# A change to a kernel

A Trainium2 kernel in raw Bass. Each change is traced through the code before it is run; then its result is given, and at the end why.

## The inputs

From the reference program:

~~~python
D_MODEL = 1024
BATCH = 1
SEQ = 256
DEPTH = 2
D_MIX = D_MODEL
W_GROUP = D_MIX // 4
HEAD_DIM = 64
ROT_DIM = HEAD_DIM // 4
ROPE_THETA = 500000.0
Q_BLOCK = 128
EPS = 1e-6
DSA_HEADS = W_GROUP // HEAD_DIM
IDX_HEADS = 8
IDX_DIM = 32
IDX_ROT = IDX_DIM // 4
DSA_TOPK = 256
NSA_HEADS = W_GROUP // HEAD_DIM
CMP_LEN = 32
CMP_STRIDE = 16
SLC_BLOCK = 64
SLC_TOPN = 16
WINDOW = 512
CONV_WIDTH = 3
POOL_GROUPS = 4
POOL_WINDOWS = (2, 4, 8, 16)
POOL_CH = W_GROUP // POOL_GROUPS
D_IN = sum(w for _, w in IN_SPLITS)
take_rows = jax.vmap(lambda a, i: a[i])
GRID_W = 64
CTX_LEN = 256
D_FF = 2816
GLA_HEADS = 4
GLA_DK = 64
GLA_DV = 128
GLA_QK = GLA_HEADS * GLA_DK
GLA_V = GLA_HEADS * GLA_DV
GLA_RANK = 16
GLA_TAU = 16.0
GLA_CHUNK = 64
MLA_HEADS = 4
MLA_D_NOPE = 128
MLA_D_ROPE = 64
MLA_D_V = 128
MLA_D_CQ = 384
MLA_D_CKV = 128
MLA_SCALE = (MLA_D_NOPE + MLA_D_ROPE) ** -0.5
NA_HEADS = 16
NA_HEAD_DIM = 64
NA_KH = 8
NA_KW = 16
ROPE_BASE = 10000.0
N_EVEN = (DEPTH + 1) // 2
def setup_inputs(seed=0):
    out = dict(first_inputs(seed))
    for name, value in second_inputs(seed + 1).items():
        if name != "x":
            out[name + "_2"] = value
    return out
def setup_inputs(seed=0):
    import zlib
    import numpy as np
    out = dict(_drawn_inputs(seed))
    spreads = {}
    factors = {'pe_cmp': 8.0,
     'gla_wg2_b_2': 2.948,
     'gla_norm_g_2': 8.0,
     'mla_q_norm_g_2': 8.0,
     'mla_kv_norm_g_2': 8.0,
     'na_rpb_2': 5.028}
    for name, (base, spread) in spreads.items():
        noise = np.random.default_rng([zlib.crc32(name.encode()), seed]).standard_normal(out[name].shape)
        drawn = base * np.exp(spread * noise) if base else spread * noise
        out[name] = __import__('jax').numpy.asarray(drawn.astype(out[name].dtype))
    for name, factor in factors.items():
        out[name] = (out[name] * factor).astype(out[name].dtype)
    return out
~~~

## The kernel

This version passes the check below. Parts that the changes do not touch are left out, as marked.

~~~python
from contextlib import ExitStack
import numpy as np
import concourse.bass as bass
from concourse import mybir
F32 = mybir.dt.float32
F32R = mybir.dt.float32r
ALU = mybir.AluOpType
ACT = mybir.ActivationFunctionType
AX = mybir.AxisListType.X
P = 128
D = 1024
KT = D // P
T = 256
DEPTH = 2
EPS = 1e-6
HD = 64
# ... lines 17 to 20 left out
NCMP = (T - 32) // 16 + 1
GC = 64
MLA_SCALE = 192.0 ** -0.5
NEG = -1e30
FLOOR = 1e29
# ... lines 26 to 31 stand in the diff
ADA_N = 36
def layer_plan():
    plan, a = [], 0
# ... lines 35 to 47 stand in the diff
    assert a == ADA_N
    return plan + [("out", k) for k in range(4)], after
PLAN, UNIT_ADA = layer_plan()
def stage_table():
    runs = []
    for l in range(DEPTH):
        runs.append((f"layer{l}", len(PLAN), SLAB))
    for l in range(DEPTH):
        for f in (1, 2):
# ... lines 57 to 63 left out
RUNS = stage_table()
START, SIZE, KIND = {}, [], []
# ... lines 66 to 72 left out
NSLABS = len(SIZE)
WHOLE = ("ada", "cmp")
def splitter(b):
    return None if KIND[b] in WHOLE else "dve"
def before(test):
    return np.concatenate([[0], np.cumsum([test(b) for b in range(NSLABS)])]).tolist()
FIRST_LEN = START["ffi100"]
# ... lines 80 to 85 stand in the diff
        at[name] = (o, n)
        o += n
    return at, o
CONST, CONST_N = columns([("ident", P), ("ones", P), ("permA", P), ("permI", P), ("permM", P), ("pairsum", GROUP)])
C1, C1_N = columns([("ropeA", 2 * T), ("ropeI", 2 * T), ("ropeC", 32), ("tri", T), ("cmpm", 32), ("invc", 2 * T)])
C2, C2_N = columns([("ropeM", 2 * T), ("gmask", 2 * GC), ("reset", 2 * T)])
VEC, VEC_N = columns([("norm", DEPTH * KT), ("fnorm", KT), ("conv", DEPTH * 6), ("pscale", DEPTH * 2), ("pe", DEPTH * 32),
                      ("adab", DEPTH * 72), ("c", 2 * KT), ("bg", 4), ("gnorm", 1), ("qnorm", 3), ("kvnorm", 1)])
SML, SML_N = columns([("poolw", DEPTH * 2 * P), ("wg2", 2 * P)])
class Idx:
    def __init__(self, base, reg=None):
        self.base, self.reg = base, reg
    def __add__(self, n):
# ... lines 99 to 105 stand in the diff
    @property
    def par(self):
        return self.d % 2
    def count(self, per_group, at_zero):
        return at_zero if self.reg is None else self.reg * per_group + at_zero
def build(nc, a):
    ctx = ExitStack()
    sems = {}
    def sig(name):
        if name not in sems:
            sems[name] = ctx.enter_context(nc.semaphore(name))
        return sems[name]
    with ctx:
        base = [(nc.sbuf_base + 63) // 64 * 64]
        limit = nc.sbuf_usable_end
        def fixed(name, shape, dt=F32):
            n = int(np.prod(shape[1:])) * 4
            t = nc.alloc_sbuf_tensor_at(name, shape, dt, offset=base[0])
            base[0] += (n + 31) // 32 * 32
            return t
        raw_at = base[0]
# ... lines 127 to 135 stand in the diff
        mod = fixed("mod", [P, DEPTH, 9, KT, 2])
        tiny = fixed("tiny", [P, 144])
        tiny2 = fixed("tiny2", [P, T])
# ... lines 139 to 152 left out
        def vcol(name, i, n=1):
            o, _ = VEC[name]
            return vec[:, o + i:o + i + n]
# ... lines 156 to 161 stand in the diff
        consts_in, acts_in = sig("consts_in"), sig("acts_in")
        out_stored = sig("out_stored")
        dve_step, act_step = sig("dve_step"), sig("act_step")
        b1 = phase([("CZ", [P, KT, 64]), ("TR", [P, 512]), ("c1", [P, C1_N]), ("MIX", [P, 8, T]), ("SM", [P, 2, 4, T]),
                    ("QK", [P, 7, T]), ("QI", [P, 3, T]), ("PT", [P, 2, 2, 512]), ("AB", [P, P + T]), ("CC", [P, 2, T]), ("CX", [P, 2, T]), ("CB", [P, 2, T]),
                    ("DU", [P, 2, 16 + T]), ("SG", [P, 8, T]), ("VT", [P, 2, T]), ("VW", [P, 2, 148]),
                    ("KC", [P, 2, 16]), ("VC", [16, P]), ("UP", [P, 2, 2 + T]), ("W2", [P, 2, 16 + T])])
# ... lines 169 to 184 left out
        def runs_of(eng, name, step):
            s0, n = START[name], dict((r[0], r[1]) for r in RUNS)[name]
# ... lines 187 to 193 left out
        def width(i, after):
            turns = 1
            if i.reg is not None:
                turns = next(turns_of(name) for name, n, _ in RUNS if START[name] <= i.base < START[name] + n)
            return max([SIZE[n] for n in range(i.base + after, i.base + after + 4 * turns, 4) if n < NSLABS], default=0)
        def high(i):
            return wh[:, i.slot if i.base < FIRST_LEN else i.base % 2, :]
# ... lines 201 to 207 stand in the diff
        def split_lo(eng, i, n, who="dve"):
            eng.wait_ge(hi_done, i.count(4, HI[i.base] + 1))
# ... lines 210 to 218 stand in the diff
                split_hi(act, i + n, width(i, n))
        def dve_ahead(dve, i):
            n = next_split(i)
            if n and splitter(i.base + n) == "dve":
                split_lo(dve, i + n, width(i, n))
        def wait_split(pe, i):
            who = splitter(i.base)
            pe.wait_ge(lo_done[who], i.count(4, LO[who][i.base] + 1))
        def slab_begin(pe, i):
            wait_split(pe, i)
            if i.d >= 2:
                pe.wait_ge(drained[i.par], i.count(2, i.d // 2))
        def product(pe, out, i, tiles, rows=slice(0, P), ready=None):
            hi, rest_ = high(i), low(i)
# ... lines 233 to 239 left out
        def dense(pe, i, chunks, kts, xhi, xlo, c0, c1_, ready=None):
# ... lines 241 to 245 left out
            m.then_inc(slab_used, 1)
        def token_major(pe, i, ntok, n, xhi, xlo, kts, krow=0):
# ... lines 248 to 254 left out
            m.then_inc(slab_used, 1)
        def dense_one(pe, i, chunks=2, ready=None):
# ... lines 257 to 260 left out
            m.then_inc(slab_used, 1)
        def bank(i):
            return PS[:, i.par, :].rearrange("p (c t) -> p c t", c=2)
# ... lines 264 to 268 left out
            def after(self, ins):
                self.n += 1
                ins.then_inc(self.sem, 1)
                self.eng.wait_ge(self.sem, self.n)
# ... lines 273 to 284 left out
        def bc(ap, n):
            return ap.unsqueeze(1).broadcast_to([ap.shape[0], n, ap.shape[1]])
        def bl(ap, n):
            return ap.unsqueeze(len(ap.shape)).broadcast_to(list(ap.shape) + [n])
        UNITS = [("S", 0), ("W", 0), ("C", 0), ("A", 0), ("S", 1), ("W", 1), ("C", 1), ("A", 1)]
        UN = len(UNITS)
# ... lines 291 to 298 stand in the diff
            return NCMP if kind == "C" else P * (blk + 1)
        names = """xl_written mix_rest x_chunk v_done cz_zero tr_ready mod_cols mod_read late_in ctx_in kc_raw conv_done
                    sq_ready rms_in rms_out xm_written perms_done roped blk_ready idx_scores_out idx_relu idx_used scores_out
                    soft_max exp_done p_ready pt_ready pt_copied pv_done o_taken pool_in pool_out var_ready root_done mixh_done
                    mixl_done gates_e kc_ready rms_sum sc_ready mod_final xm_hi xm_lo x_scaled gate_act h_hi h_lo ln_sq ln_in
                    ln_sum z_out z_in z_ln ge_in ge_done kq_ready kd_t kdt_done att_out att_masked u_out s_ready og_out oa_done
                    gq_sum gq_sq mg_hi mg_ready cq_sq cq_sum cq_ready cq_hi cq_lo qk2_ready rm_out c2_in c3_in fmax fsoft fexp
                    fnorm ftr fcopy fpv fhi flo qkv_ready""".split()
        on = {n: sig(n) for n in names}
# ... lines 308 to 319 stand in the diff
                if name.startswith("layer"):
                    for k in range(n):
                        load(Idx(START[name] + k), k)
                else:
                    runs_of(sp, name, load)
            sp.wait_ge(on["x_chunk"], KT * 7)
            sp.dma_start(a["out"], X[:, :, 0:T]).then_inc(out_stored, 16)
            sp.wait_ge(out_stored, 16)
        FFN_STAGES = {0: (0, 1, 0, 2 * T), 2: (0, 2, 6, 2 * T), 3: (1, 1, 0, 2 * T), 5: (1, 2, 6, T)}
# ... lines 329 to 340 left out
        def last_slabs(m):
            if m in (1, 4):
                s0 = START["eout" if m == 1 else "oout"]
                return [(Idx(s0 + n), slice(2 * n, 2 * n + 2)) for n in range(4)]
            s0 = START["ffo{1}{0}1".format(*FFN_STAGES[m])]
# ... lines 346 to 355 left out
        def act_modulate(act, m):
            if m == 0:
                act.wait_ge(on["ctx_in"], 16)
# ... lines 359 to 365 left out
            act.activation(X[:, :, 0:WIDTH[m]], X[:, :, 0:WIDTH[m]], ACT.Copy, scale=ALPHA).then_inc(on["x_scaled"], 1)
        def pool_modulate(pool, m):
            if m == 0:
                pool.wait_ge(on["ctx_in"], 16)
# ... lines 370 to 387 left out
        def last_pair(eng, i):
            for par in range(2):
                last = i.d - (i.d - par) % 2
                eng.wait_ge(drained[par], last // 2 + 1)
        def add_residual(dve, m, l, j, i, k, bank, inc):
# ... lines 393 to 400 left out
            if inc:
                mm.then_inc(drained[i.par], 1)
        def act_squares(act, m, i, chunks):
            n = WIDTH[m]
            act.wait_ge(drained[i.par], i.d // 2 + 1)
            act.activation(SQ[:, chunks, 0:n], X[:, chunks, 0:n], ACT.Square).then_inc(on["ln_sq"], 1)
        def pool_stats(pool, ch, m, slabs):
            n = WIDTH[m]
            for s, (i, chunks) in enumerate(slabs):
                for j, (src, sem, count) in enumerate(((X, drained[i.par], i.d // 2 + 1), (SQ, on["ln_sq"], SQUARES[m] + s + 1))):
                    pool.wait_ge(sem, count)
# ... lines 412 to 424 left out
        def post_norm(dve, ch, m):
# ... lines 426 to 433 left out
            dve.tensor_scalar(var, var, 0.0, EPS, ALU.max, ALU.add).then_inc(on["var_ready"], 1)
# ... lines 435 to 444 left out
        def act_ffn(act, m):
            l, f, j, n = FFN_STAGES[m]
            act_modulate(act, m)
            for half in range(2):
                def gate(i, k):
                    act_ahead(act, i)
                    act.wait_ge(slab_used, i.count(4, i.base + 1))
# ... lines 452 to 468 left out
        def dve_ffn(dve, ch, m):
            l, f, j, n = FFN_STAGES[m]
            dve.wait_ge(on["x_scaled"], m + 1)
            for half in range(2):
                h0 = hidden_before(m, half)
                def hidden(i, k):
# ... lines 475 to 477 left out
                    dve.tensor_tensor(hf, SI[:, i.par, 0:n], PS[:, 2 * i.par + 1, 0:n], ALU.mult)\
                        .then_inc(drained[i.par], 1)
                    dve.wait_ge(drained[i.par], i.count(2, i.d // 2 + 1))
# ... lines 481 to 487 left out
                    dve.tensor_tensor(hl, hf, hh.bitcast(F32), ALU.subtract).then_inc(on["h_lo"], 1)
                runs_of(dve, f"ffi{f}{l}{half}", hidden)
                def down(i, k):
                    dve_ahead(dve, i)
                    dve.wait_ge(slab_used, i.count(4, i.base + 1))
# ... lines 493 to 500 left out
        def pe_attend(pe, units, na, f0, g0, q_ap, k_ap, v_ap, pr, ptm):
# ... lines 502 to 512 left out
            def turn(u):
                k0, k1 = unit_keys(units, u)
                pe.wait_ge(on["fnorm"], f0 + u + 1)
                if u >= 2:
                    pe.wait_ge(on["fcopy"], f0 + u - 1)
                for kt in range((k1 - k0) // P):
                    mm = pe.transpose(PS[:, 2 + u % 2, kt * P:(kt + 1) * P], pr[:, u % 2, kt * P:(kt + 1) * P], ident)
                mm.then_inc(on["ftr"], 1)
# ... lines 521 to 540 left out
        def act_attend(act, units, na, f0, g0, scale, pr, ptm, chunk0):
# ... lines 542 to 549 left out
            def hi(g):
# ... lines 551 to 567 left out
        def dve_attend(dve, ch, units, na, f0, g0, scale, pr, chunk0):
# ... lines 569 to 586 left out
            def lo(g):
# ... lines 588 to 591 left out
                dve.tensor_tensor(xl[:, c, ctx_ * T:ctx_ * T + T], PS[:, 4 + g % 2, 0:T],
                                  xh[:, c, ctx_ * T:ctx_ * T + T].bitcast(F32), ALU.subtract).then_inc(on["flo"], 1)
# ... lines 594 to 607 left out
        def act_even(act, ch):
# ... lines 609 to 611 left out
            s0 = START["even"]
# ... lines 613 to 663 left out
        def pe_even(pe):
            s0 = START["even"]
            def gate_inputs(d):
                o, _ = SML["wg2"]
# ... lines 668 to 743 left out
            for k in range(4):
                i = Idx(START["ukv"] + k)
                if k < 2:
# ... lines 747 to 749 left out
                    mm.then_inc(slab_used, 1)
# ... lines 751 to 765 left out
        def dve_even(dve, ch):
            s0 = START["even"]
# ... lines 768 to 778 left out
            def gate_sums(d):
# ... lines 780 to 797 left out
                dve.tensor_tensor(g, bl(tot, GC), b, ALU.subtract).then_inc(on["ge_in"], 1)
# ... lines 799 to 807 left out
            for k in range(9):
# ... lines 809 to 822 left out
                dve.wait_ge(slab_used, i.base + 1)
# ... lines 824 to 832 left out
                mm.then_inc(drained[i.par], 1)
# ... lines 834 to 841 left out
            dve.tensor_tensor(CL, CQ[:, :, :], CH.bitcast(F32), ALU.subtract).then_inc(on["cq_lo"], 1)
# ... lines 843 to 888 left out
            for k in range(7):
                i = Idx(START["uq"] + k)
                dve_ahead(dve, i)
                dve.wait_ge(slab_used, i.base + 1)
# ... lines 893 to 901 left out
                mm.then_inc(drained[i.par], 1)
                if k == 0:
                    dve.wait_ge(on["gq_sum"], 1)
                    dve.tensor_scalar(rs, PS[:, 4:8, :], 1.0 / P, EPS, ALU.mult, ALU.add).then_inc(on["var_ready"], 1)
# ... lines 906 to 926 left out
            dve.tensor_tensor(LK[:, 1, 0:T], LK[:, 1, 0:T], rk, ALU.add).then_inc(on["qk2_ready"], 1)
# ... lines 928 to 934 left out
        def dve_out(dve, ch, m, l, name):
            dve.wait_ge(on["x_scaled"], m + 1)
            for k in range(4):
                i = Idx(START[name] + k)
                dve_ahead(dve, i)
                dve.wait_ge(slab_used, i.base + 1)
# ... lines 941 to 969 left out
        def dve_odd(dve, ch):
            for k in range(12):
                i = Idx(START["odd"] + k)
                dve_ahead(dve, i)
                dve.wait_ge(slab_used, i.base + 1)
# ... lines 975 to 981 left out
                mm.then_inc(drained[i.par], 1)
            dve.wait_ge(on["c3_in"], 32)
            rp = od["RPB"][:, :, :, :].rearrange("p h d c -> p (h d) c")
            dve.tensor_tensor(rp, rp, bc(od["nmask"][:, :], 112), ALU.add).then_inc(on["qkv_ready"], 1)
# ... lines 986 to 998 left out
        def _(pool):
            ch = Chain(pool, sig("pool_step"))
            M, W2, DU, UP = b1["MIX"], b1["W2"], b1["DU"], b1["UP"]
# ... lines 1002 to 1009 left out
            for l in range(DEPTH):
                s0 = START[f"layer{l}"]
                sum_squares(l)
# ... lines 1013 to 1051 stand in the diff
                pool_stats(pool, ch, m, last_slabs(m))
        @block.scalar
        def _(act):
            ch = Chain(act, act_step)
            act.dma_start(X[:, :, 0:T], a["x"]).then_inc(acts_in, 16)
            for dst, src in ((const, "const"), (vec, "vec")):
                act.dma_start(dst[:, :], a[src]).then_inc(consts_in, 16)
            def squares(n):
                act.activation(b1["MIX"][:, 2 * n:2 * n + 2, :], X[:, 2 * n:2 * n + 2, 0:T], ACT.Square).then_inc(on["sq_ready"], 1)
# ... lines 1061 to 1068 left out
            def block1(l):
                if l == 0:
                    act.wait_ge(acts_in, 16)
                    for n in range(4):
                        squares(n)
                if l == 0:
                    act.wait_ge(consts_in, 2 * 16)
# ... lines 1076 to 1081 left out
                act_root(act, tiny3[:, :])
                for k in range(KT):
                    act.wait_ge(on["rms_out"], KT * l + k + 1)
# ... lines 1085 to 1091 stand in the diff
                        if g:
                            act.wait_ge(on["mod_cols"], g)
                        act.activation(TR[:, :], PS[:, 7, :], ACT.Copy).then_inc(on["tr_ready"], 1)
# ... lines 1095 to 1108 stand in the diff
                    if k in IDX_AT:
                        blk = IDX_AT.index(k)
                        n = P * (blk + 1)
# ... lines 1112 to 1118 left out
                    if k >= 12:
                        act.wait_ge(slab_used, i.base + 1)
                        act.activation(b1["SG"][:, 2 * (k - 12):2 * (k - 12) + 2, :], bank(i), ACT.Silu)\
                            .then_inc(drained[i.par], 1)
# ... lines 1123 to 1125 left out
                for u in range(UN):
# ... lines 1127 to 1136 left out
                    m.then_inc(on["pt_copied"], 1)
                    if u == 1:
                        act.wait_ge(on["mix_rest"], l + 1)
# ... lines 1140 to 1145 stand in the diff
                    i = Idx(s0 + PLAN.index(("out", k)))
                    act_ahead(act, i)
                    act.wait_ge(drained[i.par], i.d // 2 + 1)
# ... lines 1149 to 1153 left out
        def turn_group(pe, l, g):
            pe.wait_ge(on["tr_ready"], GROUPS * l + g + 1)
            o, _ = CONST["pairsum"]
# ... lines 1157 to 1160 left out
        def ada_slab(pe, l, pos, n):
            i = Idx(START[f"layer{l}"] + pos)
            g, j = n // GROUP, n % GROUP
# ... lines 1164 to 1178 stand in the diff
        def _(pe):
            pe.wait_ge(consts_in, 2 * 16)
            pe.wait_ge(on["sc_ready"], 1)
            def scores(l, u):
# ... lines 1183 to 1186 left out
                for g in range(4):
# ... lines 1188 to 1190 left out
                    if kind == "C":
                        rhs = b1["KC"][r, 0, 0:NCMP]
                    else:
                        rhs = b1["QK"][r, {"A": 2, "S": 5, "W": 6}[kind], 0:keys_of(u)]
# ... lines 1195 to 1209 stand in the diff
                for tt in range(2):
                    for k in range(KT):
                        for j, (x, w) in enumerate(((xh, high(i)), (xh, low(i)), (xl, high(i)))):
                            m = pe.matmul(PS[:, i.par, tt * 256:tt * 256 + n], x[:, k, tt * P:(tt + 1) * P],
                                          w[:, k * n:(k + 1) * n], start=k == 0 and j == 0, stop=k == KT - 1 and j == 2)
                m.then_inc(slab_used, 1)
            def block1(l):
                pe.wait_ge(on["rms_in"], l + 1)
                pe.matmul(PS[:, 4, 0:T], ones, tiny2[:, :], start=True, stop=True).then_inc(on["rms_sum"], 1)
                s0 = START[f"layer{l}"]
                perm = (cst("permI"), cst("permA"))
                for pos, (kind, k) in enumerate(PLAN[:UNIT_ADA[-1][0][0]]):
                    i = Idx(s0 + pos)
                    if kind == "ada":
# ... lines 1224 to 1230 stand in the diff
                    else:
                        dense_one(pe, i, 1 if k == 7 else 2, None if k else (on["xl_written"], KT * l))
                    if k == 2:
                        for par in range(2):
                            pe.wait_ge(drained[par], (i.d - 2 + par) // 2 + 1)
                        pe.matmul(PS[:, 2, :], perm[0], b1["QI"][:, 0:2, :], start=True, stop=True)
                        pe.matmul(PS[:, 3, 0:T], perm[0], b1["QI"][:, 2, :], start=True, stop=True).then_inc(on["perms_done"], 1)
                    if k == 5:
                        pe.wait_ge(drained[1 - i.par], (i.d - 1) // 2 + 1)
                        pe.wait_ge(drained[i.par], (i.d - 2) // 2 + 1)
# ... lines 1241 to 1255 left out
                    if k == 14:
                        pe.wait_ge(on["kc_raw"], l + 1)
                        pe.matmul(PS[:, 4, 0:NCMP], perm[1], b1["KC"][:, 0, 0:NCMP], start=True, stop=True)
                        pe.transpose(PS[0:16, 4, P:2 * P], b1["KC"][:, 1, :], ident).then_inc(on["perms_done"], 1)
                last_pair(pe, Idx(s0 + PLAN.index(("in", IN_N - 1))))
                pe.wait_ge(on["mod_read"], GROUPS * l + 1)
                pe.wait_ge(on["late_in"], 2 * 16)
                pe.wait_ge(on["pool_in"], l + 1)
                for c in range(2):
                    o, _ = SML["poolw"]
# ... lines 1266 to 1314 left out
        def _(dve):
            ch = Chain(dve, dve_step)
            M, W2, DU = b1["MIX"], b1["W2"], b1["DU"]
# ... lines 1318 to 1385 left out
            def rope(l, j):
# ... lines 1387 to 1394 left out
                dve.tensor_tensor(t[:, :, :], t[:, :, :], rt, ALU.add).then_inc(on["roped"], 1)
# ... lines 1396 to 1401 left out
                ch.after(dve.tensor_tensor(b1["KC"][:, 0, 0:NCMP], b1["KC"][:, 0, 0:NCMP], cs[:, 0:NCMP], ALU.mult))
                ch.after(dve.tensor_tensor(b1["KC"][:, 0, 0:NCMP], b1["KC"][:, 0, 0:NCMP], tiny[:, 128:128 + NCMP], ALU.add))
# ... lines 1404 to 1406 left out
            def block1(l):
                if l:
                    dve.wait_ge(on["mod_final"], l)
                else:
                    dve.wait_ge(acts_in, 16)
                    dve.wait_ge(consts_in, 2 * 16)
# ... lines 1413 to 1422 left out
                s0 = START[f"layer{l}"]
# ... lines 1424 to 1426 left out
                def mod_group(g):
                    dve.wait_ge(on["mod_cols"], GROUPS * l + g + 1)
# ... lines 1429 to 1433 left out
                    for half in range(2):
                        m = dve.tensor_tensor(out[:, half, :, :, :], src[:, half, :, :, :],
# ... lines 1436 to 1449 stand in the diff
                        dve.wait_ge(slab_used, i.base + 1)
                    if k == 0:
                        m = dve.tensor_copy(QI[:, 0:2, :], bank(i))
# ... lines 1453 to 1455 left out
                    elif k in (2, 3, 4):
                        o = {2: 0, 3: 3, 4: 5}[k]
                        m = dve.tensor_copy(QK[:, o:o + 2, :], bank(i))
                    elif k == 5:
                        m = dve.tensor_copy(b1["VT"][:, :, :], bank(i))
# ... lines 1461 to 1467 stand in the diff
                        m = dve.tensor_copy(DU[:, :, 16:16 + T], bank(i))
                    if k < 12:
                        m.then_inc(drained[i.par], 1)
                    if k == 3:
                        if l == 0:
                            dve.wait_ge(on["late_in"], 2 * 16)
                        rope(l, 0)
                    if k == 6:
                        dve.wait_ge(drained[i.par], i.d // 2 + 1)
                        dve.tensor_copy(tiny[:, 64:88].rearrange("p (b g) -> p b g", b=2), b1["VW"][:, :, P + 8:P + 20])\
# ... lines 1478 to 1490 stand in the diff
                    if k == 11:
                        top_rounds(0, 4)
                        top_mask(0)
                    if k == 12:
# ... lines 1495 to 1502 stand in the diff
                        top_rounds(1, 3)
                        top_mask(1)
# ... lines 1505 to 1516 left out
                dve.wait_ge(on["conv_done"], l + 1)
                dve.tensor_tensor(M[:, 4:6, :], M[:, 4:6, :], b1["SG"][:, 4:6, :], ALU.mult).then_inc(on["mix_rest"], 1)
# ... lines 1519 to 1536 left out
                for k in range(4):
                    i = Idx(s0 + PLAN.index(("out", k)))
                    dve_ahead(dve, i)
                    dve.wait_ge(slab_used, i.base + 1)
                    m = dve.tensor_tensor(X[:, 2 * k:2 * k + 2, 0:T], X[:, 2 * k:2 * k + 2, 0:T], bank(i), ALU.add)
                    m.then_inc(drained[i.par], 1)
                for par in range(2):
                    last = i.d - (i.d - par) % 2
                    dve.wait_ge(drained[par], last // 2 + 1)
                mod_group(GROUPS - 1)
                dve.wait_ge(on["mod_read"], GROUPS * (l + 1))
# ... lines 1548 to 1577 left out
def rope_tables(pos_angles, head, rot, interleaved=False):
# ... lines 1579 to 1581 left out
    for p in range(P):
# ... lines 1583 to 1587 left out
        else:
            half = rot // 2
# ... lines 1590 to 1592 left out
def constants():
    t = np.arange(T)
    inv = lambda base, n: (np.float32(base) ** (-np.arange(n, dtype=np.float32) / n)).astype(np.float32)
# ... lines 1596 to 1598 left out
    cc, sc_, _ = rope_tables(ang(np.arange(16) * 16 + 31, inv(500000.0, 8)), 64, 16)
    f = inv(10000.0, 16)
    cm, sm, pm = rope_tables(np.concatenate([ang(t // 64, f), ang(t % 64, f)], 1), 64, 64, True)
# ... lines 1602 to 1610 left out
    invc = np.stack([[1.0 / np.minimum(t + 1, win[p // HD][c]) for c in range(2)] for p in range(P)]).reshape(P, -1)
# ... lines 1612 to 1621 left out
def pack(x, norm_w, w_in, w_out, conv_w, pe_cmp, w_cmp_k, w_cmp_v, pool_w, pool_scale, final_norm_w,
# ... lines 1623 to 1630 left out
    whole = lambda w: np.stack([slab(w, chunk(seq, 2 * n), chunk(seq, 2 * n + 1)) for n in range(4)])
    s = spans(IN_SPLITS)
    dup = lambda n: np.concatenate([s[n], s[n]])
    for l in range(DEPTH):
        w = w_in[l]
        pair = lambda n: slab(w, chunk(s[n]), chunk(s[n], 1))
        va = rows_by_partition(w, np.concatenate([dup("a_v"), dup("b_vs")])).reshape(P, -1)
        g = s["b_g"].reshape(2, 2, 3).transpose(2, 1, 0).reshape(-1)
        tok = lambda w_, c: rows_by_partition(w_, c).reshape(P, -1)
# ... lines 1640 to 1647 stand in the diff
    for l in range(DEPTH):
        for f, wi, wo in ((1, ffn1_w_in_2[l], ffn1_w_out_2[l]), (2, ffn2_w_in_2[l], ffn2_w_out_2[l])):
            for half in range(2):
# ... lines 1651 to 1658 left out
    tok = lambda w_, c: rows_by_partition(w_, c).reshape(P, -1)
# ... lines 1660 to 1664 left out
    kv = np.arange(1024).reshape(4, 256)
# ... lines 1666 to 1701 left out
~~~

## The check

Each version is built for the chip and then run in the instruction-level simulator with its race detector on. The run must end, and the outputs must be finite and agree with the reference within bounds. A version can fail by a data race, a semaphore race, a deadlock, NaN or inf, wrong values, a read of memory that it has not written, or a refusal by the build. The simulator fills memory that was never written with NaN and refuses most reads of bytes that still belong to an earlier tile. The race detector takes semaphore waits and drains, with what follows from them, as order. Queue order serves between TensorE's matmuls and transposes, except in the row-tile case below; on another engine it does not order a compute instruction's write after an earlier compute instruction's read, whatever the distance. It also counts as data races, when nothing orders them, two engines on one PSUM bank and 32-partition quadrant, reads included; two matmuls from different row tiles of one tiling mode into one bank and quadrant; and two Pool instructions in which different Q7 cores both read or both write the same 16 partitions, the cores being counted from each operand's start partition. A wait on an engine's compute instruction covers its earlier compute instructions. Most reads of SBUF or PSUM bytes last written under another tensor's name are refused, padding included.

## Change 1, to the kernel above

~~~diff
--- before.py
+++ after.py
@@ -26,6 +26,7 @@
 TAKEN = -3e38
 SLAB = 2 * KT * P
 RING = 4
+LENT_RING = 3
 IN_N = 16
 IDX_AT = [9, 11]
 GROUP, GROUPS = 12, 3
@@ -35,13 +36,13 @@
     for k in range(IN_N):
         plan.append(("in", k))
         if k == 12:
-            plan += [("cmp", 0), ("cmp", 1)]
-        if k:
+            plan.append(("cmp", 0))
+        for _ in range(0 if k == 0 else 1 if k < 9 else 2):
             plan.append(("ada", a))
             a += 1
     after = {}
     for u in range(-1, 8):
-        n = 3 if u < 2 else 2
+        n = 2 if u < 6 else 0
         after[u] = [(len(plan) + j, a + j) for j in range(n)]
         plan += [("ada", a + j) for j in range(n)]
         a += n
@@ -80,6 +81,8 @@
 BANKED = before(lambda b: KIND[b] not in WHOLE)
 HI = before(lambda b: KIND[b] not in WHOLE)
 LO = {"dve": before(lambda b: splitter(b) == "dve")}
+SPLIT = [b for b in range(NSLABS) if KIND[b] not in WHOLE]
+LENT = [b for b in range(NSLABS) if KIND[b] in WHOLE]
 def columns(parts):
     at, o = {}, 0
     for name, n in parts:
@@ -99,7 +102,13 @@
         return Idx(self.base + n, self.reg)
     @property
     def slot(self):
-        return self.base % RING
+        return BANKED[self.base] % RING
+    @property
+    def turn(self):
+        return BANKED[self.base] // RING
+    @property
+    def lent(self):
+        return self.base - BANKED[self.base]
     @property
     def d(self):
         return BANKED[self.base]
@@ -127,9 +136,12 @@
         raw = fixed("raw", [P, RING, SLAB])
         rest = nc.alloc_sbuf_tensor_at("rest", [P, RING, SLAB], F32R, offset=raw_at)
         wh = fixed("wh", [P, RING, SLAB], F32R)
+        x_at = base[0]
         X = fixed("X", [P, KT, 2 * T])
         xh = fixed("xh", [P, KT, 2 * T], F32R)
         xl = fixed("xl", [P, KT, 2 * T], F32R)
+        lent = [nc.alloc_sbuf_tensor_at(f"lent{n}", [P, KT, 2 * T], F32, offset=x_at + n * KT * 2 * T * 4)[:, :, T:2 * T]
+                for n in range(LENT_RING)]
         const = fixed("const", [P, CONST_N])
         vec = fixed("vec", [P, VEC_N])
         sml = fixed("sml", [P, SML_N])
@@ -156,6 +168,7 @@
         ident, ones = cst("ident"), cst("ones")
         PS = ctx.enter_context(nc.psum_tensor("PS", [P, 8, 512], F32))
         slab_full = [sig(f"slab_full{s}") for s in range(RING)]
+        lent_full = [sig(f"lent_full{s}") for s in range(LENT_RING)]
         hi_done, slab_used = sig("hi_done"), sig("slab_used")
         lo_done = {"dve": sig("lo_done_dve")}
         drained = [sig("drained_even"), sig("drained_odd")]
@@ -201,7 +214,7 @@
         def low(i):
             return rest[:, i.slot, :] if i.base < FIRST_LEN else wh[:, 2 + i.base % 2, :]
         def split_hi(act, i, n):
-            act.wait_ge(slab_full[i.slot], i.count(16, 16 * (i.base // RING + 1)))
+            act.wait_ge(slab_full[i.slot], i.count(16, 16 * (i.turn + 1)))
             if i.base >= FIRST_LEN:
                 act.wait_ge(slab_used, i.count(4, i.base - 1))
             act.activation(high(i)[:, 0:n], raw[:, i.slot, 0:n], ACT.Copy).then_inc(hi_done, 1)
@@ -210,9 +223,9 @@
             eng.tensor_tensor(low(i)[:, 0:n], raw[:, i.slot, 0:n], high(i)[:, 0:n].bitcast(F32),
                               ALU.subtract).then_inc(lo_done[who], 1)
         def next_split(i):
-            if i.base + 2 < FIRST_LEN:
-                return 2 if KIND[i.base + 2] not in WHOLE else 0
-            return 1 if i.base + 1 >= FIRST_LEN and width(i, 1) else 0
+            if i.base < FIRST_LEN - 1:
+                return SPLIT[i.d + 2] - i.base if i.d + 2 < BANKED[FIRST_LEN] else 0
+            return 1 if width(i, 1) else 0
         def act_ahead(act, i):
             n = next_split(i)
             if n:
@@ -291,8 +304,7 @@
         CZ, TR, c1 = b1["CZ"], b1["TR"], b1["c1"]
         SMF = b1["SM"][:, :, :, :].rearrange("p a b c -> p (a b c)")
         CXF = b1["CX"][:, :, :].rearrange("p c t -> p (c t)")
-        BLK = b1["PT"][:, 0, 0, :].rearrange("p (n j) -> p n j", n=16)
-        KCV = b1["PT"][:, 1, 0, 0:T]
+        BLK = b1["PT"][:, 0, 0, :].rearrange("p (v n j) -> p v n j", v=2, n=16)
         ccol = lambda name: cst(name, c1, C1)
         def keys_of(u):
             kind, blk = UNITS[u]
@@ -308,12 +320,19 @@
         block = ctx.enter_context(nc.Block())
         @block.sync
         def _(sp):
+            sp.wait_ge(acts_in, 16)
             for name, n, f in RUNS:
                 def load(i, k, name=name):
+                    if KIND[i.base] in WHOLE:
+                        if i.lent >= LENT_RING:
+                            sp.wait_ge(slab_used, LENT[i.lent - LENT_RING] + 1)
+                        sp.dma_start(lent[i.lent % LENT_RING], a[name][k].rearrange("p (k n) -> p k n", k=KT))\
+                            .then_inc(lent_full[i.lent % LENT_RING], 16)
+                        return
                     if i.base >= RING + FIRST_LEN:
                         sp.wait_ge(lo_done["dve"], i.count(4, LO["dve"][i.base - RING] + 1))
-                    elif i.base >= RING:
-                        sp.wait_ge(slab_used, i.count(4, i.base - RING + 1))
+                    elif i.d >= RING:
+                        sp.wait_ge(slab_used, i.count(4, SPLIT[i.d - RING] + 1))
                     src = a[name][bass.ds(k, 1)].rearrange("a p n -> p (a n)") if i.reg is not None else a[name][k]
                     f = SIZE[i.base]
                     sp.dma_start(raw[:, i.slot, 0:f], src[:, 0:f]).then_inc(slab_full[i.slot], 16)
@@ -1013,39 +1032,35 @@
                 def copied(k):
                     d = BANKED[s0 + PLAN.index(("in", k))]
                     pool.wait_ge(drained[d % 2], d // 2 + 1)
-                for pos, (kind, n) in enumerate(PLAN):
-                    if l == 0 and (kind, n) == ("ada", 7):
-                        pool.wait_ge(consts_in, 2 * 16)
-                        pool.wait_ge(on["late_in"], 2 * 16)
-                    if (kind, n) == ("ada", 9):
-                        copied(8)
-                        copied(9)
-                        ch.after(pool.tensor_tensor(UP[:, :, 2:], b1["CC"][:, :, :], b1["CX"][:, :, :], ALU.mult))
-                        tap = b1["CX"]
-                        for c in range(2):
-                            y = M[:, 4 + c, :]
-                            ch.after(pool.tensor_scalar(y, UP[:, c, 0:T], vcol("conv", l * 6 + c), None, ALU.mult))
-                            for j in (1, 2):
-                                ch.after(pool.tensor_scalar(tap[:, c, :], UP[:, c, j:j + T], vcol("conv", l * 6 + 2 * j + c), None, ALU.mult))
-                                ch.after(pool.tensor_tensor(y, y, tap[:, c, :], ALU.add))
-                    if (kind, n) == ("ada", 10):
-                        copied(10)
-                        ch.after(pool.tensor_tensor(W2[:, :, 1:], DU[:, :, 1:], DU[:, :, 0:15 + T], ALU.add))
-                        pm, inv = b1["CC"], ccol("invc").rearrange("p (c t) -> p c t", c=2)
-                        lo, hi = slice(0, HD), slice(HD, P)
-                        a4 = M[:, 0:3, :].rearrange("p c t -> p (c t)")[:, 0:2 * (T + 16)].rearrange("p (c t) -> p c t", c=2)
-                        a8 = CXF[:, 0:T + 16]
-                        ch.after(pool.tensor_tensor(pm[lo, 0, :], W2[lo, 0, 16:], inv[lo, 0, :], ALU.mult))
-                        ch.after(pool.tensor_tensor(a4[:, :, 3:], W2[:, :, 3:], W2[:, :, 1:14 + T], ALU.add))
-                        ch.after(pool.tensor_tensor(pm[hi, 0, :], a4[hi, 0, 16:], inv[hi, 0, :], ALU.mult))
-                        ch.after(pool.tensor_tensor(a8[:, 7:], a4[:, 1, 7:], a4[:, 1, 3:12 + T], ALU.add))
-                        ch.after(pool.tensor_tensor(pm[lo, 1, :], a8[lo, 16:], inv[lo, 1, :], ALU.mult))
-                        ch.after(pool.tensor_tensor(W2[:, 1, 16:], a8[:, 16:], a8[:, 8:8 + T], ALU.add))
-                        ch.after(pool.tensor_tensor(pm[hi, 1, :], W2[hi, 1, 16:], inv[hi, 1, :], ALU.mult))
-                        pool.tensor_tensor(W2[:, :, 16:], pm[:, :, :], DU[:, :, 16:], ALU.subtract).then_inc(on["pool_in"], 1)
-                    if (kind, n) == ("ada", 13):
-                        copied(11)
-                        pool.tensor_tensor(M[:, 4:6, :], M[:, 4:6, :], b1["CB"][:, :, :], ALU.mult).then_inc(on["conv_done"], 1)
+                if l == 0:
+                    pool.wait_ge(consts_in, 2 * 16)
+                    pool.wait_ge(on["late_in"], 2 * 16)
+                copied(8)
+                copied(9)
+                ch.after(pool.tensor_tensor(UP[:, :, 2:], b1["CC"][:, :, :], b1["CX"][:, :, :], ALU.mult))
+                tap = b1["CX"]
+                for c in range(2):
+                    y = M[:, 4 + c, :]
+                    ch.after(pool.tensor_scalar(y, UP[:, c, 0:T], vcol("conv", l * 6 + c), None, ALU.mult))
+                    for j in (1, 2):
+                        ch.after(pool.tensor_scalar(tap[:, c, :], UP[:, c, j:j + T], vcol("conv", l * 6 + 2 * j + c), None, ALU.mult))
+                        ch.after(pool.tensor_tensor(y, y, tap[:, c, :], ALU.add))
+                copied(10)
+                ch.after(pool.tensor_tensor(W2[:, :, 1:], DU[:, :, 1:], DU[:, :, 0:15 + T], ALU.add))
+                pm, inv = b1["CC"], ccol("invc").rearrange("p (c t) -> p c t", c=2)
+                lo, hi = slice(0, HD), slice(HD, P)
+                a4 = M[:, 0:3, :].rearrange("p c t -> p (c t)")[:, 0:2 * (T + 16)].rearrange("p (c t) -> p c t", c=2)
+                a8 = CXF[:, 0:T + 16]
+                ch.after(pool.tensor_tensor(pm[lo, 0, :], W2[lo, 0, 16:], inv[lo, 0, :], ALU.mult))
+                ch.after(pool.tensor_tensor(a4[:, :, 3:], W2[:, :, 3:], W2[:, :, 1:14 + T], ALU.add))
+                ch.after(pool.tensor_tensor(pm[hi, 0, :], a4[hi, 0, 16:], inv[hi, 0, :], ALU.mult))
+                ch.after(pool.tensor_tensor(a8[:, 7:], a4[:, 1, 7:], a4[:, 1, 3:12 + T], ALU.add))
+                ch.after(pool.tensor_tensor(pm[lo, 1, :], a8[lo, 16:], inv[lo, 1, :], ALU.mult))
+                ch.after(pool.tensor_tensor(W2[:, 1, 16:], a8[:, 16:], a8[:, 8:8 + T], ALU.add))
+                ch.after(pool.tensor_tensor(pm[hi, 1, :], W2[hi, 1, 16:], inv[hi, 1, :], ALU.mult))
+                pool.tensor_tensor(W2[:, :, 16:], pm[:, :, :], DU[:, :, 16:], ALU.subtract).then_inc(on["pool_in"], 1)
+                copied(11)
+                pool.tensor_tensor(M[:, 4:6, :], M[:, 4:6, :], b1["CB"][:, :, :], ALU.mult).then_inc(on["conv_done"], 1)
             sum_squares(2)
             for m in range(6):
                 pool_modulate(pool, m)
@@ -1085,7 +1100,6 @@
                     act.activation(xh[:, k, 0:T], b1["MIX"][:, k, :], ACT.Copy).then_inc(on["xm_written"], 1)
                 s0 = START[f"layer{l}"]
                 def ada_step(pos, a_):
-                    act_ahead(act, Idx(s0 + pos))
                     if a_ % GROUP == GROUP - 1:
                         g = GROUPS * l + a_ // GROUP
                         act.wait_ge(slab_used, s0 + pos + 1)
@@ -1095,14 +1109,13 @@
                 for pos, (kind, k) in enumerate(PLAN[:UNIT_ADA[-1][0][0]]):
                     i = Idx(s0 + pos)
                     if kind != "in":
-                        ada_step(pos, k) if kind == "ada" else act_ahead(act, i)
+                        if kind == "ada":
+                            ada_step(pos, k)
                         continue
                     act_ahead(act, i)
                     if l == 0 and k == 1:
                         act.dma_start(c1[:, :], a["c1"]).then_inc(on["late_in"], 16)
                         act.dma_start(sml[:, :], a["sml"]).then_inc(on["late_in"], 16)
-                    if l == 0 and k == 8:
-                        act.dma_start(X[:, :, T:2 * T], a["ctx"]).then_inc(on["ctx_in"], 16)
                     if k == 7:
                         act.wait_ge(on["gates_e"], 2 * l + 1)
                         act.activation(tiny[:, 64:88], tiny[:, 64:88], ACT.Exp, scale=-1.0).then_inc(on["gates_e"], 1)
@@ -1140,6 +1153,9 @@
                         act.activation(xh[:, 4:8, 0:T], b1["MIX"][:, 4:8, :], ACT.Copy).then_inc(on["mixh_done"], 1)
                     for step in UNIT_ADA[u]:
                         ada_step(*step)
+                if l == DEPTH - 1:
+                    act.wait_ge(slab_used, LENT[-1] + 1)
+                    act.dma_start(X[:, :, T:2 * T], a["ctx"]).then_inc(on["ctx_in"], 16)
                 act.wait_ge(on["o_taken"], 4 * l + 4)
                 act.activation(xh[:, 0:4, 0:T], b1["MIX"][:, 0:4, :], ACT.Copy).then_inc(on["mixh_done"], 1)
                 for k in range(4):
@@ -1164,15 +1180,16 @@
             if j == 0:
                 if g:
                     turn_group(pe, l, g - 1)
-                if GROUPS * l + g:
+                if g != 1 and GROUPS * l + g:
                     pe.wait_ge(on["mod_read"], GROUPS * l + g)
             half, row = j // (GROUP // 2), 2 * (j % (GROUP // 2))
-            pe.wait_ge(slab_full[i.slot], 16 * (i.base // RING + 1))
+            slab_ = lent[i.lent % LENT_RING]
+            pe.wait_ge(lent_full[i.lent % LENT_RING], 16 * (i.lent // LENT_RING + 1))
             for e in range(2):
                 for q in range(4):
                     k = 2 * q + e
                     m = pe.matmul(PS[32 * q:32 * q + 32, 7, half * 256:half * 256 + 256], CZ[:, k, 32 - row:64 - row],
-                                  raw[:, i.slot, k * 256:(k + 1) * 256], start=row == 0 and e == 0,
+                                  slab_[:, k, :], start=row == 0 and e == 0,
                                   stop=j % (GROUP // 2) == GROUP // 2 - 1 and e == 1)
             m.then_inc(slab_used, 1)
         @block.tensor
@@ -1195,15 +1212,13 @@
                     o = (h // 2) * T
                     m = pe.matmul(PS[:, 2 + (u % 2) * 2 + h % 2, o:o + keys_of(u)], lhs, rhs, start=True, stop=True)
                 m.then_inc(on["scores_out"], 1)
-            def compress(l, i, s):
+            def compress(l, i):
                 pe.wait_ge(on["idx_relu"], 2 * l + 2)
                 pe.wait_ge(on["blk_ready"], l + 1)
-                pe.wait_ge(slab_full[i.slot], 16 * (i.base // RING + 1))
-                for half in range(2):
-                    r = slice(half * HD, half * HD + HD)
-                    for j in range(16):
-                        m = pe.matmul(PS[:, 2 + half, 0:16], raw[r, i.slot, j * P:(j + 1) * P], BLK[r, :, s * 16 + j],
-                                      start=s == 0 and j == 0, stop=s == 1 and j == 15)
+                pe.wait_ge(lent_full[i.lent % LENT_RING], 16 * (i.lent // LENT_RING + 1))
+                for j in range(16):
+                    m = pe.matmul(PS[:, 2, 0:32], lent[i.lent % LENT_RING][:, j // 2, (j % 2) * P:(j % 2) * P + P],
+                                  BLK[:, :, :, j], start=j == 0, stop=j == 15)
                 m.then_inc(slab_used, 1)
             def token_one(pe, i, n):
                 slab_begin(pe, i)
@@ -1224,7 +1239,7 @@
                         ada_slab(pe, l, pos, k)
                         continue
                     if kind == "cmp":
-                        compress(l, i, k)
+                        compress(l, i)
                         continue
                     if k == 5 or k == 6:
                         token_one(pe, i, 256 if k == 5 else 148)
@@ -1436,14 +1451,14 @@
                                               bl(vec[:, o:o + n].rearrange("p (q s c) -> p q s c", q=2, c=2)[:, half, :, :], 2), ALU.add)
                     m.then_inc(on["mod_read"], 1)
                 def ada_step(pos, a_):
-                    dve_ahead(dve, Idx(s0 + pos))
                     if a_ % GROUP == 0 and a_:
                         mod_group(a_ // GROUP - 1)
                 QI, QK = b1["QI"], b1["QK"]
                 for pos, (kind, k) in enumerate(PLAN[:UNIT_ADA[-1][0][0]]):
                     i = Idx(s0 + pos)
                     if kind != "in":
-                        ada_step(pos, k) if kind == "ada" else dve_ahead(dve, i)
+                        if kind == "ada":
+                            ada_step(pos, k)
                         continue
                     dve_ahead(dve, i)
                     if k < 12:
@@ -1461,7 +1476,13 @@
                     elif k == 6:
                         m = dve.tensor_copy(b1["VW"][:, :, :], bank(i)[:, :, 0:148])
                     elif k == 7:
-                        m = dve.tensor_copy(KCV, bank(i)[:, 0, :])
+                        o = VEC["pe"][0] + 32 * l
+                        for kv in range(2):
+                            r = slice(kv * HD, kv * HD + HD)
+                            for late in range(2):
+                                tok = bank(i)[r, 0, 16 * late:16 * late + 240].rearrange("p (n j) -> p n j", j=16)
+                                m = dve.tensor_tensor(BLK[late * HD:late * HD + HD, kv, 0:NCMP, :], tok,
+                                                      bc(vec[r, o + 16 * late:o + 16 * late + 16], NCMP), ALU.add)
                     elif k in (8, 9, 11):
                         m = dve.tensor_copy(b1[{8: "CC", 9: "CX", 11: "CB"}[k]][:, :, :], bank(i))
                     elif k == 10:
@@ -1478,13 +1499,7 @@
                             .then_inc(on["gates_e"], 1)
                         rope(l, 1)
                     if k == 7:
-                        dve.wait_ge(drained[i.par], i.d // 2 + 1)
-                        o = VEC["pe"][0] + 32 * l
-                        for half in range(2):
-                            kv = KCV[:, 16 * half:16 * half + 240].rearrange("p (n j) -> p n j", j=16)
-                            m = dve.tensor_tensor(BLK[:, 0:NCMP, 16 * half:16 * half + 16], kv,
-                                                  bc(vec[:, o + 16 * half:o + 16 * half + 16], NCMP), ALU.add)
-                        dve.memset(BLK[:, NCMP:16, :], 0.0).then_inc(on["blk_ready"], 1)
+                        dve.memset(BLK[:, :, NCMP:16, :], 0.0).then_inc(on["blk_ready"], 1)
                     if k == 10:
                         top_sum(l, 0)
                         top_rounds(0, 4)
@@ -1495,8 +1510,12 @@
                         top_sum(l, 1)
                         top_rounds(1, 2)
                     if k == 13:
-                        dve.wait_ge(slab_used, s0 + PLAN.index(("cmp", 1)) + 1)
-                        dve.tensor_copy(b1["KC"][:, :, :], PS[:, 2:4, 0:16]).then_inc(on["kc_raw"], 1)
+                        dve.wait_ge(slab_used, s0 + PLAN.index(("cmp", 0)) + 1)
+                        for half in range(2):
+                            r = slice(half * HD, half * HD + HD)
+                            dve.tensor_copy(b1["KC"][r, 0, :], PS[0:HD, 2, 0:16])
+                            m = dve.tensor_copy(b1["KC"][r, 1, :], PS[HD:P, 2, 16:32])
+                        m.then_inc(on["kc_raw"], 1)
                         dve.wait_ge(on["kc_raw"], l + 1)
                         top_rounds(1, 3)
                     if k == 14:
@@ -1640,8 +1659,8 @@
         dense = [pair("a_qi"), slab(w, np.tile(s["a_ki"], 4), dup("a_k")), pair("a_q"), pair("b_q"), slab(w, dup("b_ks"), dup("b_kw")),
                  va, tok(w, np.concatenate([dup("b_vw"), s["a_wi"], g])), slab(w, np.concatenate([s["b_kc"], s["b_vc"]]))]
         dense += [pair(n) for n in ("c_c", "c_x", "d_u", "c_b", "a_gate", "b_gate", "c_gate", "d_gate")]
-        cw = np.concatenate([np.tile(v[l].reshape(32, HD, HD), (1, 1, 2)).transpose(1, 0, 2) for v in (w_cmp_k, w_cmp_v)], 0)
-        slabs = {"in": dense, "cmp": cw.reshape(P, 2, -1).transpose(1, 0, 2), "out": whole(w_out[l]),
+        cw = np.concatenate([v[l].reshape(2, 16, HD, HD).transpose(0, 2, 1, 3).reshape(P, 16, HD) for v in (w_cmp_k, w_cmp_v)], 2)
+        slabs = {"in": dense, "cmp": [cw.reshape(P, -1)], "out": whole(w_out[l]),
                  "ada": [tok(ada_w_2[l], np.arange(n * 256, n * 256 + 256)) for n in range(ADA_N)]}
         out[f"layer{l}"] = np.stack([np.pad(slabs[kind][n], ((0, 0), (0, SLAB - slabs[kind][n].shape[1]))) for kind, n in PLAN])
     cols = np.arange(DFF)
~~~

### Trace

**Step 1. The hunks in order.**
- `LENT_RING = 3`; the plan now has one `cmp` slab, two `ada` slabs after each `in` from 9 on, and unit `ada` slabs only for u = -1..5.
- `SPLIT` and `LENT` list the split and the whole slabs. `slot`, `turn` and `lent` count each kind alone.
- `lent0..2` are F32 names over columns T:2T of X, xh and xl, with new semaphores `lent_full`.
- `split_hi` waits by `turn`; `next_split` jumps to the split slab two further on.
- `BLK` becomes [P, v, n, j] and `KCV` goes.
- The loader sends whole slabs to `lent` and split slabs to `raw`.
- Pool's work leaves the plan loop and keeps its `copied` waits.
- ACT and DVE lose the look-ahead at `ada` and `cmp`. The ctx DMA moves after the units of the last layer.
- PE reads `lent`, skips `mod_read` at g = 1, and compresses into bank 2 alone.
- DVE builds BLK from the bank and copies KC by halves; the packing of `cw` changes.

**Step 2. Plan count.** `in` 1..8 give 8 ada slabs and `in` 9..15 give 14, so 22. Units -1..5 give 14, total 36, and `assert a == ADA_N` holds. The order near the end is in14, ada18, ada19, in15, ada20, ada21, then ada22..35, then out0..3. A layer has 16+1+36+4 = 57 slabs, 37 of them lent, so FIRST_LEN is 114 and BANKED[114] is 40.

**Step 3. Lent bytes.** X, xh and xl are each 8*512*4 = 16384 bytes, already a multiple of 32, so `x_at + n * KT * 2 * T * 4` meets their starts exactly. Each view is [P, 8, 256], which is 2048 elements, one SLAB. Are these bytes read under the right name? The DMA writes `lent[...]`, PE waits `16 * (i.lent // LENT_RING + 1)` and reads the same name. Slab lent n waits for `LENT[i.lent - LENT_RING] + 1` uses. The ctx write to X follows `slab_used` of LENT[-1]. The printed block-1 accesses to X and xh stay in 0:T.

**Step 4. Compress.** `cw` has rows (late, d) and columns (j, kv, e). The moving operand `BLK[:, :, :, j]` gives 32 columns (v, n). K stands in PS[0:64, 2, 0:16] and V in PS[64:128, 2, 16:32], the two blocks that are copied. Token 16*late + 16*n + j stops at 16+239 = 255, inside T. Column n = 15 is zeroed by the memset that raises `blk_ready`, so nothing unwritten is read. Each DVE instruction here takes at most one PSUM input, as the Trainium skill's PSUM page requires. The arithmetic agrees.

**Step 5. The mode switch at 114.** Slabs 110..113 have d = 36..39 and slots 0..3. Slab 114 writes wh[0] and wh[2] after `slab_used` reaches 113, which covers 110 and 112. Raw reuse for d = 40 waits SPLIT[36]+1 = 111. In the register loops, groups of four keep slot and turn consistent, because 74 lent slabs are a constant offset there.

**Step 6. `mod_read` skipped at g = 1.** Could group 0's columns be overwritten before DVE reads them? The next `turn_group` is at ada24, in unit 0. Before the units PE still has `pe.wait_ge(on["mod_read"], GROUPS * l + 1)`. The bank that `turn_group` writes is left out, so a conflict before that wait stays unsettled.

**Step 7. Does the look-ahead wait on something behind it?** `act_ahead(act, i)` runs at the top of each `in` slab, and `split_hi` waits for `slab_full` of the slab that `next_split` names. The loader is one in-order stream: `load(Idx(START[name] + k), k)` for k in plan order, with its waits on `sp`.
- First trip, l = 0, in1: SPLIT[3] is in3, with ada0, in2 and ada1 loaded first. Three lent slots are free, so no wait arises.
- Middle trip, in9: in11 stands behind ada8, ada9, in10, ada10, ada11. ada11 needs ada8 used, which follows in9 on PE. in9 was split two trips earlier, and the printed lines require nothing later of ACT.
- in11: in13 stands behind ada12, ada13, in12, cmp, ada14, ada15. ada15 is lent 16 and needs lent 13, which is ada13. PE at ada12 needs `tr_ready` 1, which ACT raises at ada11's step, before in11. The skipped `mod_read` keeps DVE out of this chain.
- in12: in14 stands behind cmp, ada14, ada15, in13, ada16 and ada17. ada17 needs ada14, and compress needs the relu of in11, issued earlier. This closes.

**Step 8. The same walk at in14.** Here d = 14, and 16 < BANKED[FIRST_LEN] = 40, so `SPLIT[i.d + 2]` is SPLIT[16]. Splits 0..15 are in0..in15, so SPLIT[16] is out0. ACT waits slab_full0 >= 16*(4+1) = 80 before it goes on with in14.

`sp` reaches out0 only after ada18..ada35. ada27 is lent 28 and waits `slab_used` of lent 25, which is ada24. PE at ada24 has j = 0 and g = 2, so it calls `turn_group(pe, l, 1)`, whose first line waits `tr_ready` >= 2.

The second `tr_ready` is ACT's copy in `ada_step` for ada23. ada23 belongs to u = -1, outside `PLAN[:UNIT_ADA[-1][0][0]]`, so ACT issues it after the whole `in` loop, behind the wait at in14.

The ring is closed: ACT waits for out0's load, `sp` waits for ada24 used, PE cannot pass ada24 without ACT. DVE's `split_lo` for out0, issued by `dve_ahead` at in14, waits on `hi_done` and sticks as well. The earlier `next_split` returned 0 where the slab two on was whole, which left this wait out; the new one has no such exit.

**Step 9. Can anything free it?** `slab_full0` is raised only by loads into slot 0 of `raw`. in0, in4, in8 and in12 give 64, and the fifth 16 is out0's own. No printed alternative loads out0 earlier. Every wait is static, so the ring does not depend on the schedule.

**Step 10. Remaining places.** Pool's order is unchanged, and its waits on `drained`, `consts_in` and `late_in` remain. The ctx DMA is never reached.

**Step 11. Weighing.** The stop at in14 of layer 0 is certain on every schedule. The only other doubt, the bank of `turn_group`, is possible and unseen. The forecast is a hang: ACT at in14, `sp` at ada27 and PE no later than ada24 wait on each other for ever.

Verdict before the run: it deadlocks (chance of passing: 4 in 100).

### Result

The version deadlocked.

~~~text
DeadlockException: Deadlock detected!
simulate(): machine quiescent with 27 timeline(s) still parked — deadlock:
  core 0 I-1318: parked on SemWait { wait: SyncWait { sync_type: semaphore, id: 129, ant_name: Some("sq_ready"), wait_mode: sem_ge_imm, wait_value: Some(5), wait_reg: None }, receive_overhead_ns: 35 }
  core 0 I-14112: parked on SemWait { wait: SyncWait { sync_type: semaphore, id: 107, ant_name: Some("hi_done"), wait_mode: sem_ge_imm, wait_value: Some(17), wait_reg: None }, receive_overhead_ns: 7 }
  core 0 I-1855: parked on SemWait { wait: SyncWait { sync_type: semaphore, id: 100, ant_name: Some("slab_full0"), wait_mode: sem_ge_imm, wait_value: Some(80), wait_reg: None }, receive_overhead_ns: 8 }
[cut]
~~~

## Trying a fix

Step 8 found it: slab_full0 at 80 is ACT at in14 asking for out0's load, hi_done at 17 is DVE's split_lo of the same slab; sq_ready at 5 is likely Pool downstream. The message is cut. At in15 the same slip asks for out1. Both splits belong after the units.

~~~diff
--- before.py
+++ after.py
@@ -1113,5 +1113,6 @@
                             ada_step(pos, k)
                         continue
-                    act_ahead(act, i)
+                    if k < IN_N - 2:
+                        act_ahead(act, i)
                     if l == 0 and k == 1:
                         act.dma_start(c1[:, :], a["c1"]).then_inc(on["late_in"], 16)
@@ -1161,4 +1162,7 @@
                 for k in range(4):
                     i = Idx(s0 + PLAN.index(("out", k)))
+                    if k == 0:
+                        for n in range(2):
+                            split_hi(act, i + n, width(i, n))
                     act_ahead(act, i)
                     act.wait_ge(drained[i.par], i.d // 2 + 1)
@@ -1461,5 +1465,6 @@
                             ada_step(pos, k)
                         continue
-                    dve_ahead(dve, i)
+                    if k < IN_N - 2:
+                        dve_ahead(dve, i)
                     if k < 12:
                         dve.wait_ge(slab_used, i.base + 1)
@@ -1556,4 +1561,7 @@
                 for k in range(4):
                     i = Idx(s0 + PLAN.index(("out", k)))
+                    if k == 0:
+                        for n in range(2):
+                            split_lo(dve, i + n, width(i, n))
                     dve_ahead(dve, i)
                     dve.wait_ge(slab_used, i.base + 1)
~~~

ACT reaches the units without asking for out0, so ada23's tr_ready copy frees PE at ada24, and the loader passes ada35 before the out loop. Both engines still split in slab order, so hi_done and lo_done keep their counts, and layer 1 follows the same walk. The new risk is slight; the units, mod_read at ada24 and the bank of turn_group, never reached before, weigh more because their lines are left out. Chance of passing: 77 in 100.

The patched version passed the check.

The run confirms that out0 and out1 can be split after the units; the patched version was not run on a chip. The patch cures the fault. It moves these two splits behind the units; whether they could stand at the last `ada` steps instead was not run. The forecast's "never reached before" is false for `turn_group`'s first call: PE had already made it at `ada12` in the run that deadlocked, though the call at `ada24` was new. Pool's part in the message was a guess at left-out lines.

## Why change 1 failed

A look-ahead may wait only for a slab that the in-order loader can reach without anything that the waiting engine issues after that wait. This comes from the code and the message.

The loader stops before the slab that Step 8 names: `ada25` is lent 26 and needs `LENT[23]`, which is `ada22`, used. PE meets `last_pair` for `in15` first. That needs `in14` drained, and ACT does this only after its `act_ahead`. The ring is ACT, `sp`, PE.

In the passing kernel `next_split` looked only two positions on, so `out0` was split at an `ada` step near it.

Waits that can never be met would hang a chip as well: the Trainium skill, "Debugging Trainium Hangs", lists unsatisfiable waits as a cause.

The trace in hindsight. The forecast was right. Step 8 decided it: `out0`, the value 80 and DVE's stop on `hi_done` all match the message.

Step 8's "`sp` waits for ada24 used" is false, and so is Step 11's "`sp` at ada27": `sp` stops at `ada25`, waiting for `ada22`. PE stops earlier than `turn_group`, at `last_pair`. The sleeping places of `sp` and PE are cut from the message, so this rests on the code.

Step 6's open doubt about `turn_group`'s bank rested on left-out lines; the patched version keeps that code, and the check finds no conflict.

To carry over. When a look-ahead is changed to count only some slabs while one queue still loads all kinds in order, find for each such slab what the loader must pass first, and whether a later instruction of the waiting engine is needed to free it.
